# A change to a kernel

A Trainium2 kernel in raw Bass for eight cores. Each change is traced through the code before it is run; then its result is given, and at the end why.

## The inputs

From the reference program:

~~~python
D_MODEL = 1024
BATCH = 1
SEQ = 512
DEPTH = 1
HEAD_DIM = 64
H_A = 4
H_B = 4
H_C = 4
KV_C = 2
H_D = 4
N_MIXERS = 4
D_MIX = HEAD_DIM * (H_A + H_B + H_C + H_D)
N_IN = 3 * HEAD_DIM * H_A + 3 * HEAD_DIM * H_B + HEAD_DIM * (H_C + 2 * KV_C) + 3 * HEAD_DIM * H_D + H_D
DILATED_GROUPS = ((128, 1), (512, 4), (2048, 16))
BAND_BLOCK = 128
MOBA_BLOCK = 256
MOBA_TOPK = 3
MOBA_Q_CHUNK = 128
SWA_WINDOW = 128
FOX_Q_BLOCK = 128
N_BUCKETS = 32
T5_MAX_DISTANCE = 2048
N_BIAS_HEADS = H_A + H_B + H_C
D_FF = -(-(8 * D_MODEL) // (3 * 256)) * 256
EPS = 1e-6
NEG = -1e30
SCALE = HEAD_DIM ** -0.5
kernel_name = 'hybrid_parallel_heads_dilated_moba_swa_fox'
_drawn_inputs = setup_inputs
def setup_inputs(seed: int = 0) -> dict:
    key = jax.random.key(seed)
    ks = jax.random.split(key, 13)
    nrm = jax.random.normal
    return {
        'x': nrm(ks[0], (BATCH, SEQ, D_MODEL), jnp.float32),
        'norm1_g': 1.0 + 0.1 * nrm(ks[1], (DEPTH, D_MODEL), jnp.float32),
        'w_in': nrm(ks[2], (DEPTH, D_MODEL, N_IN), jnp.float32) * D_MODEL ** -0.5,
        'f_bias': 2.0 + 0.5 * nrm(ks[3], (DEPTH, H_D), jnp.float32),
        'sinks': 0.5 * nrm(ks[4], (DEPTH, H_C), jnp.float32),
        'mix_norm_g': 1.0 + 0.1 * nrm(ks[5], (DEPTH, D_MIX), jnp.float32),
        'w_out': nrm(ks[6], (DEPTH, D_MIX, D_MODEL), jnp.float32) * D_MIX ** -0.5,
        'norm2_g': 1.0 + 0.1 * nrm(ks[7], (DEPTH, D_MODEL), jnp.float32),
        'w_gate': nrm(ks[8], (DEPTH, D_MODEL, D_FF), jnp.float32) * D_MODEL ** -0.5,
        'w_up': nrm(ks[9], (DEPTH, D_MODEL, D_FF), jnp.float32) * D_MODEL ** -0.5,
        'w_down': nrm(ks[10], (DEPTH, D_FF, D_MODEL), jnp.float32) * D_FF ** -0.5,
        'rel_bias': 0.5 * nrm(ks[11], (N_BUCKETS, N_BIAS_HEADS), jnp.float32),
        'final_g': 1.0 + 0.1 * nrm(ks[12], (D_MODEL,), jnp.float32),
    }
def setup_inputs(seed=0):
    import zlib
    import numpy as np
    out = dict(_drawn_inputs(seed))
    spreads = {}
    factors = {'sinks': 8.0}
    for name, (base, spread) in spreads.items():
        noise = np.random.default_rng([zlib.crc32(name.encode()), seed]).standard_normal(out[name].shape)
        drawn = base * np.exp(spread * noise) if base else spread * noise
        out[name] = __import__('jax').numpy.asarray(drawn.astype(out[name].dtype))
    for name, factor in factors.items():
        out[name] = (out[name] * factor).astype(out[name].dtype)
    return out
~~~

## The kernel

This version passes the check below. Parts that the changes do not touch are left out, as marked.

~~~python
from contextlib import ExitStack
import numpy as np
import concourse.bass as bass
from concourse import mybir
F32 = mybir.dt.float32
F32R = mybir.dt.float32r
ALU = mybir.AluOpType
ACT = mybir.ActivationFunctionType
P = 128
CORES = 8
SEQ = 512
OWN = SEQ // CORES
D_MODEL = 1024
HEAD_DIM = 64
N_BUCKETS = 32
T5_MAX_DISTANCE = 2048
D_FF = 2816
EPS = 1e-6
NEG = -1e30
SCALE = HEAD_DIM ** -0.5
LOWEST = -3.0e38
NT = SEQ // P
NK = D_MODEL // P
FC = D_FF // P
PAIRS = 8
GROUP_D, GROUP_C, GROUP_A, GROUP_B = range(4)
MIX_AT = [768, 512, 0, 256]
Q_AT = [2048, 1536, 0, 768]
K_AT = [2304, 1792, 256, 1024]
V_AT = [2560, 1920, 512, 1280]
F_AT = 2816
GROUP_COLS = 4 * HEAD_DIM
HEADS_D = 4
V_COLS = GROUP_COLS + HEADS_D
C_KEYS = 256
ROW = SEQ + OWN
BIAS_HEADS = 12
BIAS_ROW = {GROUP_A: 0, GROUP_B: 4, GROUP_C: 8}
MASK_ROW = BIAS_HEADS
WARM_UP = 4
PIECE = 4 * V_COLS
RAW = 21
SPLIT = 4
GU = SEQ
CHUNKS = -(-D_FF // GU)
PART_ROWS = P
HALF = SEQ // 2
OVER_X, OVER_W = 2 * NT, 2 * SPLIT
BIAS_SLOTS, VALS_SLOTS = 1, 2
SLOTS = RAW + OVER_X + OVER_W + BIAS_SLOTS + VALS_SLOTS
AFTER_TILES = range(RAW, RAW + OVER_X)
AFTER_SPLITS = range(AFTER_TILES.stop, AFTER_TILES.stop + OVER_W)
AFTER_SCORES = range(AFTER_SPLITS.stop, AFTER_SPLITS.stop + BIAS_SLOTS)
AFTER_VALUES = range(AFTER_SCORES.stop, SLOTS)
SUM_COLS = 32
X_SLOTS = -(-NK * SEQ // PIECE)
PROJ_BANKS = (0, 1, 6)
FIRST_BANKS = (0, 1, 6, 2, 3, 4)
SCORE, TURN, VALUE = 2, 4, 7
def group_of(pair):
    return pair // 2
def head_of(pair, side):
    c = pair % 2
    return c + 2 * side if group_of(pair) == GROUP_C else 2 * c + side
def gu_width(c):
    return min(GU, D_FF - c * GU)
TURNED_TILES = [j + NK // 2 * high for j in range(NK // 2) for high in range(2)]
def seat_of(pair, side):
    return 1 - side if pair % 2 == 1 and group_of(pair) != GROUP_C else side
def width_of(pair):
    return C_KEYS if group_of(pair) == GROUP_C else SEQ
def pieces():
    order = [("k", GROUP_D, a) for a in range(2)] + [("v", GROUP_D, half) for half in range(2)]
    order += [("q", GROUP_D, half) for half in range(2)]
    order += [("k", GROUP_C, 0), ("v", GROUP_C, 0)]
    order += [(kind, g, part) for kind, g in (("k", GROUP_A), ("v", GROUP_A), ("k", GROUP_B), ("q", GROUP_C), ("v", GROUP_B),
                                              ("q", GROUP_A), ("q", GROUP_B)) for part in range(2)]
    order += [("out", n, 0) for n in range(PAIRS)]
    order += [("gu", c, part) for c in range(CHUNKS) for part in TURNED_TILES]
    order += [("down", f, 0) for f in range(FC)]
    return order
PIECES = pieces()
PIECE_AT = {what: p for p, what in enumerate(PIECES)}
def is_split(p):
    return PIECES[p][0] in "kv"
SPLIT_PIECES = [p for p in range(len(PIECES)) if is_split(p)]
SPLIT_AT = {p: i for i, p in enumerate(SPLIT_PIECES)}
def piece_width(what):
    if what[0] == "gu":
        return 2 * gu_width(what[1])
    return PIECE if what[:2] == ("v", GROUP_D) else NK * P
WIDTHS = [piece_width(what) for what in PIECES]
STARTS = np.concatenate([[0], np.cumsum([P * w for w in WIDTHS])]).tolist()
def plan():
# ... lines 95 to 97 left out
    def free(slot, held):
        if len(slot_of) < len(PIECES):
            slot_of.append((slot, held))
    for s in range(RAW):
        free(s, ("none",) if s < RAW - X_SLOTS else ("x",))
    def step(*what):
        events.append(what)
    def job(*what):
        jobs[what] = len(jobs)
        step(*what)
    def split(p):
        step("split", p)
        free(slot_of[p][0], ("raw", p))
    used_at = {}
    def spend(*what):
        used_at[PIECE_AT[what]] = len(used_at) + 1
    def used(p):
        if not is_split(p):
            free(slot_of[p][0], ("raw", p))
        elif SPLIT_AT[p] + SPLIT < len(SPLIT_PIECES):
            split(SPLIT_PIECES[SPLIT_AT[p] + SPLIT])
        else:
            for part in range(2):
                free(AFTER_SPLITS[part * SPLIT + SPLIT_AT[p] % SPLIT], ("split", p))
    def use(*what):
        used(PIECE_AT[what])
    def scores(g):
        step("scores", g)
        for n in (2 * g, 2 * g + 1):
            step("max", n)
    def exp(n):
        step("exp", n)
    def turn(n):
        step("turn", n)
        step("keep", n)
    def values(n):
        step("values", n)
        step("mix", n)
        if n % 2 == 1:
            step("square_mix", n // 2)
    def project_k(g, a):
        job("project_k", g, a)
        spend("k", g, a)
        step("drain_k", g, a)
        use("k", g, a)
    def project_tile(g, t):
        job("project_v", g, t)
        if t == NT - 1:
            for half in range(2):
                spend("v", g, half)
    def project_v(g, tiles):
        for t in tiles:
            project_tile(g, t)
            step("drain_v", g, t)
            if g == GROUP_B:
                for i in range(2):
                    free(AFTER_TILES[2 * t + i], ("tile", t))
            if t == NT - 1:
                for half in range(2):
                    use("v", g, half)
    def project_q(g):
        for half in range(2):
            if half == 0:
                job("project_q", g, half)
                use("q", g, half)
            else:
                step("project_q", g, half)
            spend("q", g, half)
        step("drain_q", g)
        use("q", g, 1)
    def turn_q(g):
        job("turn_q", g)
        step("drain_turned_q", g)
    def norm_mix(g):
        job("norm_mix", g)
        step("scale_mix", g)
    def turn_mix(g):
        job("turn_mix", g)
        step("drain_mix", g)
    def out(n, *halves):
        for half in halves:
            step("out", n, half)
            if half == 1:
                spend("out", n, 0)
                use("out", n, 0)
# ... lines 183 to 337 left out
def band_constants():
# ... lines 339 to 346 left out
    bands = (dist <= 128).astype(int) + (dist % 4 == 0) + (dist % 16 == 0)
    add = np.zeros((BIAS_HEADS + 1, ROW), np.float32)
    add[0:4] = np.where(causal & (bands > 0), np.log(np.maximum(bands, 1)), NEG)
    add[4:8] = np.where(causal, 0.0, NEG)
    add[8:12] = np.where(causal & (dist < 128), 0.0, NEG)
    add[MASK_ROW] = np.where(causal, 0.0, NEG)
    return onehot, add
CONSTS = {"ident": P, "flip": P, "fold": P, "ones": 1, "pick": 2 * P}
CONST_AT = dict(zip(CONSTS, np.cumsum([0] + list(CONSTS.values())).tolist()))
CONST_COLS = sum(CONSTS.values())
FULL_COLS = CONST_AT["pick"]
REST_AT = 32
PICK_ROWS = REST_AT + HEADS_D
def matrix_constants():
# ... lines 361 to 368 left out
    for pair in range(2):
        for side in range(2):
            seat = seat_of(pair, side)
            for at in (0, REST_AT):
                parts["pick"][at + head_of(pair, side), pair, seat * OWN:(seat + 1) * OWN] = 1.0
    return np.concatenate([np.asarray(parts[name], np.float32).reshape(P, -1) for name in CONSTS], axis=1)
VECTORS = {"norm1": NK, "norm2": NK, "mix": PAIRS, "sink": 2, "f_bias": 1}
VECTOR_AT = dict(zip(VECTORS, np.cumsum([0] + list(VECTORS.values())).tolist()))
def hybrid_layer(nc, x_turned, x_own, weights, vectors, consts, rel_bias, onehot, band_add, future, final_gain, out):
    EVENTS, JOBS, SLOT_OF, USED_AT = plan()
    LANDED_AT = [sum(slot == SLOT_OF[p][0] for slot, _ in SLOT_OF[2:p + 1]) for p in range(len(PIECES))]
    JOB_ORDER = list(JOBS)
    TURN_JOBS = [what for what in JOB_ORDER if what[0].startswith("turn")]
    bias_rows = nc.dram_tensor("bias_rows", (BIAS_HEADS, ROW), F32, kind="Internal")
    with ExitStack() as ctx:
        def sb(name, shape, dt=F32):
            return ctx.enter_context(nc.sbuf_tensor(name, shape, dt))
        def sem(name):
            return ctx.enter_context(nc.semaphore(name))
        raw = sb("raw", [P, RAW, PIECE])
        keys = sb("keys", [P, 4, SEQ])
        keys_c = sb("keys_c", [P, C_KEYS])
        vals = sb("vals", [P, 2, NT, V_COLS])
        vals_c = sb("vals_c", [P, C_KEYS // P, P])
        vals_c_turned = sb("vals_c_turned", [P, C_KEYS])
        q_rows = sb("q_rows", [P, P])
        q_turned = sb("q_turned", [P, PAIRS, OWN])
        bias = sb("bias", [P, 6, SEQ])
        probs = sb("probs", [P, 3, SEQ])
        probs_turned = sb("probs_turned", [P, 2, SEQ])
        mix = sb("mix", [P, PAIRS * HEAD_DIM])
        with ExitStack() as first:
            decay = first.enter_context(nc.sbuf_tensor("decay", [PICK_ROWS, SEQ], F32R))
            pick = first.enter_context(nc.sbuf_tensor("pick", [PICK_ROWS, 2 * P], F32R))
        mix_turned = sb("mix_turned", [P, PAIRS, OWN])
        unread_rows = sb("unread", [P, P + OWN])
        unread = unread_rows[:, 0:P]
# ... lines 406 to 413 left out
        z_rstd = sb("z_rstd", [P, 1])
        sink_e = sb("sink_e", [P, PAIRS])
        total_c = sb("total_c", [P, PAIRS])
        inv = sb("inv", [P, PAIRS])
        h2 = sb("h2", [P, NK, OWN])
        rstd_row = sb("rstd_row", [P, SEQ])
        gain_rows = sb("gain_rows", [P, SEQ])
        const = sb("const", [P, CONST_COLS])
        vec = sb("vec", [P, sum(VECTORS.values())])
        table = sb("table", [N_BUCKETS, BIAS_HEADS])
        minus_half = sb("minus_half", [P, NT])
        mean = sb("mean", [P, NT])
        rstd = sb("rstd", [P, NT])
        rstd_q = sb("rstd_q", [P, 1])
        top = sb("top", [P, PAIRS])
        shift = sb("shift", [P, PAIRS])
        total = sb("total", [P, PAIRS])
        def flat(t, parts, width):
            names = "abcd"[:len(t.shape) - 1]
            return t[0:parts].rearrange(f"p {' '.join(names)} -> p ({' '.join(names)})")[:, 0:width]
        keys_flat, vals_flat = flat(keys, P, 4 * SEQ), flat(vals, P, 2 * NT * V_COLS)
        squares = [bias[:, i, :] for i in range(6)] + [vals_flat[:, NT * V_COLS + i * SEQ:NT * V_COLS + (i + 1) * SEQ]
                                                       for i in range(2)]
        sums = probs[:, 2, :]
        valid = keys[:, 3, :]
        hot = flat(probs, N_BUCKETS, ROW)
        rows = flat(probs_turned, BIAS_HEADS, ROW)
        zeros = mix[0:HEADS_D, 0:SEQ]
        gain_row, future_row, ones_row = flat(keys, 1, D_MODEL), keys[0:1, 2, :], q_rows[0:1, :]
        z = keys[:, 1, :]
        x_rows = keys[:, 2, :]
        z_gained = x_rows
        y = keys[:, 3, :]
        bias_flat = flat(bias, P, 6 * SEQ)
        hidden = bias_flat[:, 0:FC * OWN].rearrange("p (f t) -> p f t", t=OWN)
        late = [buf[:, i * NK * P:(i + 1) * NK * P] for buf, parts in ((bias_flat[:, FC * OWN:], BIAS_SLOTS),
                                                                       (vals_flat, VALS_SLOTS)) for i in range(parts)]
        gu_rows = (flat(q_turned, P, SEQ), rstd_row)
        x_own_turned = h2
        unread_z = [mix[:, 0:HALF], mix[:, HALF:]]
        silu = probs[:, 1, 0:GU // P * OWN].rearrange("p (b t) -> p b t", t=OWN)
        with ExitStack() as first:
            h = first.enter_context(nc.sbuf_tensor("h", [P, NT, NK, 2, P], F32R))
            w_hi = first.enter_context(nc.sbuf_tensor("w_hi", [P, SPLIT, PIECE], F32R))
            w_lo = first.enter_context(nc.sbuf_tensor("w_lo", [P, SPLIT, PIECE], F32R))
        tile_slots = sb("tile_slots", [P, OVER_X, NK * P])
        split_slots = sb("split_slots", [P, OVER_W, PIECE])
        ps = ctx.enter_context(nc.psum_tensor("ps", [P, 8, SEQ], F32))
# ... lines 462 to 471 left out
        zeros_ready = sem("zeros_ready")
# ... lines 473 to 487 left out
        mean_ready = sem("mean_ready")
        rstd_ready = sem("rstd_ready")
        rstd_spread = sem("rstd_spread")
        rstd_kept = sem("rstd_kept")
        v_tiles_done = sem("v_tiles_done")
        turns_done = sem("turns_done")
        keys_ready = sem("keys_ready")
        vc_ready = sem("vc_ready")
        values_kept = sem("values_kept")
        q_rows_ready = sem("q_rows_ready")
        queries_ready = sem("queries_ready")
        gates_turned = sem("gates_turned")
        gate_step = sem("gate_step")
        softplus_ready = sem("softplus_ready")
        table_done = sem("table_done")
        rows_ready = sem("rows_ready")
        rows_stored = sem("rows_stored")
        bias_landed = [sem(f"bias_landed{n}") for n in range(PAIRS)]
        bias_ready = sem("bias_ready")
        scores_ready = sem("scores_ready")
        top_ready = sem("top_ready")
        shift_ready = sem("shift_ready")
        exp_ready = sem("exp_ready")
        sink_ready = sem("sink_ready")
        total_ready = sem("total_ready")
        inv_ready = sem("inv_ready")
        turned = sem("turned")
        turned_kept = sem("turned_kept")
        values_ready = sem("values_ready")
        mixed = sem("mixed")
        g_squared = sem("g_squared")
        g_rstd_ready = sem("g_rstd_ready")
        g_folded = sem("g_folded")
        g_mean_ready = sem("g_mean_ready")
        mix_scaled = sem("mix_scaled")
# ... lines 523 to 543 left out
        out_stored = sem("out_stored")
        def as_f32(ap):
            return ap.bitcast(F32)
        def constant(name, parts=P):
            return const[0:parts, CONST_AT[name]:CONST_AT[name] + CONSTS[name]]
        def vector(name, i, parts=P):
            return vec[0:parts, VECTOR_AT[name] + i:VECTOR_AT[name] + i + 1]
        def bank_of(what):
            j = JOBS[what]
            return ps[:, FIRST_BANKS[j] if j < len(FIRST_BANKS) else PROJ_BANKS[j % 3], :]
        def full(g):
            return g if g < GROUP_C else g - 1
        def keys_count(g, a):
            return {GROUP_D: 1, GROUP_C: 3, GROUP_A: 4, GROUP_B: 6}[g] + a
        def mixed_count(n):
            return sum(1 + seat_of(i, 0) for i in range(n + 1))
        def values_count(g, t):
            return {GROUP_D: 1, GROUP_C: NT + 1, GROUP_A: NT + 2, GROUP_B: 2 * NT + 2}[g] + t
        def drained(what):
            kind, g = what[0], what[1] if len(what) > 1 else 0
# ... lines 564 to 574 left out
        def done(what):
# ... lines 576 to 578 left out
            if kind.startswith("turn"):
                return turns_done, TURN_JOBS.index(what) + 1
            if kind == "project_v" and what[2] < NT - 1:
                return v_tiles_done, (NT - 1) * full(what[1]) + what[2] + 1
            last = {"project_k": ("k", *what[1:]), "project_v": ("v", what[1], 1), "project_vc": ("v", GROUP_C, 0),
# ... lines 584 to 587 left out
        def wait_bank(eng, what):
            j = JOBS[what]
            if j >= len(FIRST_BANKS):
                eng.wait_ge(*drained(JOB_ORDER[j - (3 if j >= len(FIRST_BANKS) + 3 else len(FIRST_BANKS))]))
        def wait_job(eng, what):
            eng.wait_ge(*done(what))
        def wait_split(eng, p):
            at = SPLIT_AT[p]
            eng.wait_ge(split_lo[at % SPLIT], at // SPLIT + 1)
        x_raw = [flat(raw, P, RAW * PIECE)[:, (RAW - X_SLOTS) * PIECE + k * SEQ:(RAW - X_SLOTS) * PIECE + (k + 1) * SEQ]
                 for k in range(NK)]
        def by_tiles(row):
            return row.rearrange("p (t c) -> p t c", c=P)
        def side_rows(side):
            return slice(side * OWN, (side + 1) * OWN)
        def half_cols(half):
            return slice(half * HALF, (half + 1) * HALF)
        def gate_bank(c):
            return ps[:, TURN + c % 2, 0:2 * OWN * (gu_width(c) // P)].rearrange("p (b s t) -> p b s t", s=2, t=OWN)
        def table_bank(part):
            return (VALUE, TURN + 1)[part]
        def value_bank(n):
            return ps[:, VALUE, n % 2 * HEAD_DIM:(n % 2 + 1) * HEAD_DIM]
        def y_bank(half):
            return ps[:, SCORE + half, 0:HALF]
        def turned_y_bank(half):
            return ps[:, TURN + half, 0:HALF]
        def y_done(half):
            return (out_done, 1) if half == 0 else (pieces_used, USED_AT[PIECE_AT["out", PAIRS - 1, 0]])
        def spread_bank(row):
            return ps[:, TURN + 1 if row == 0 else PROJ_BANKS[2], :]
        def z_done(half):
            return (down_done, 1) if half == 0 else (pieces_used, len(PIECES))
        def bias_of(n):
            if group_of(n) == GROUP_C:
                return bias[:, 5, n % 2 * C_KEYS:(n % 2 + 1) * C_KEYS]
            return bias[:, {GROUP_D: 0, GROUP_A: 1 + n % 2, GROUP_B: 3 + n % 2}[group_of(n)], :]
        def raw_piece(p):
            s, width = SLOT_OF[p][0], WIDTHS[p]
            if s < RAW:
                return raw[:, s, 0:width]
            if s in AFTER_TILES:
                return tile_slots[:, s - AFTER_TILES.start, 0:width]
            if s in AFTER_SPLITS:
                return split_slots[:, s - AFTER_SPLITS.start, 0:width]
            return late[s - AFTER_SCORES.start][:, 0:width]
        def wait_landed(eng, p):
            eng.wait_ge(slot_landed[SLOT_OF[p][0]], 16 * LANDED_AT[p])
        def store(eng, half):
            cols = half_cols(half)
            for side in range(2):
                eng.dma_start(out[:, side * SEQ + cols.start:side * SEQ + cols.stop], z[side_rows(side), cols])\
                    .then_inc(out_stored, 16)
        def first_half(half):
            return slice(half * NK * P // 2, (half + 1) * NK * P // 2)
        def low_part(eng, p):
            at = SPLIT_AT[p]
            eng.wait_ge(split_hi[at % SPLIT], at // SPLIT + 1)
            eng.tensor_tensor(w_lo[:, at % SPLIT, 0:WIDTHS[p]], raw_piece(p),
                              as_f32(w_hi[:, at % SPLIT, 0:WIDTHS[p]]), ALU.subtract).then_inc(split_lo[at % SPLIT], 1)
        block = ctx.enter_context(nc.Block())
        @block.sync
        def _(sp):
            def weights_of(p):
                return bass.AP(tensor=weights.tensor, offset=STARTS[p], ap=[[WIDTHS[p], P], [1, WIDTHS[p]]])
            def load(p):
                slot, held = SLOT_OF[p]
                if held[0] == "x":
                    sp.wait_ge(x_lo, NK)
                    sp.wait_ge(squared, NK)
                elif held[0] == "raw" and is_split(held[1]):
                    wait_split(sp, held[1])
                elif held[0] in ("raw", "split"):
                    sp.wait_ge(pieces_used, USED_AT[held[1]])
                elif held[0] == "tile":
                    wait_job(sp, ("project_v", GROUP_B, held[1]))
                elif held[0] == "scores":
                    sp.wait_ge(top_ready, PAIRS)
                elif held[0] == "values":
                    sp.wait_ge(values_ready, PAIRS)
                sp.dma_start(raw_piece(p), weights_of(p)).then_inc(slot_landed[slot], 16)
            def load_first(p, half):
                cols = first_half(half)
                sp.dma_start(raw_piece(p)[:, cols], weights_of(p)[:, cols]).then_inc(first_landed[p][half], 16)
            def load_x(k):
                sp.dma_start(x_raw[k], x_turned[k]).then_inc(x_landed[k], 16)
            load_first(0, 0)
            sp.dma_start(vec[:], vectors).then_inc(vec_landed, 16)
            for k in range(NK // 2):
                load_x(k)
            load_first(0, 1)
            for k in range(NK // 2, NK):
                load_x(k)
            load_first(1, 0)
            load_first(1, 1)
            load(2)
            sp.dma_start(hot, onehot).then_inc(table_landed, 16)
            sp.dma_start(table[:], rel_bias).then_inc(table_landed, 16)
            sp.dma_start(rows, band_add[0:BIAS_HEADS, :]).then_inc(table_landed, 16)
            load(3)
            sp.dma_start(const[:, 0:FULL_COLS], consts[:, 0:FULL_COLS]).then_inc(const_landed, 16)
            sp.dma_start(const[0:PICK_ROWS, FULL_COLS:], consts[0:PICK_ROWS, FULL_COLS:]).then_inc(pick_landed, 16)
            for p in range(4, 8):
                load(p)
            sp.wait_ge(rows_ready, 2)
            sp.dma_start(bias_rows.ap(), rows).then_inc(rows_stored, 16)
            for p in (8, 9, 10):
                load(p)
            for p in range(11, len(PIECES)):
                load(p)
            sp.wait_ge(z_scaled[1], 1)
            store(sp, 1)
            sp.wait_ge(out_stored, 64)
        @block.gpsimd
        def _(pool):
            def load_bias(n, side):
                g, w = group_of(n), width_of(n)
                if g == GROUP_D:
                    src = bass.AP(tensor=band_add.tensor, offset=MASK_ROW * ROW, ap=[[1, OWN], [1, w]])
                else:
                    src = bass.AP(tensor=bias_rows, offset=(BIAS_ROW[g] + head_of(n, side)) * ROW + SEQ - w, ap=[[1, OWN], [1, w]])
                pool.dma_start(bias_of(n)[side_rows(seat_of(n, side)), :], src).then_inc(bias_landed[n], 16)
            pool.memset(q_turned[:], 0.0).then_inc(zeros_ready, 1)
            pool.memset(minus_half[:], -0.5).then_inc(zeros_ready, 1)
            pool.memset(ones_row, 1.0).then_inc(zeros_ready, 1)
            pool.memset(zeros, 0.0).then_inc(zeros_ready, 1)
            pool.memset(as_f32(decay[:]), 0.0).then_inc(zeros_ready, 1)
            for e in EVENTS:
                if e[0] == "sum_squares":
                    pool.wait_ge(x_lo, NK)
                    pool.tensor_tensor(x_own_turned[:], as_f32(h[:, NT - 1, :, 0, OWN:]), as_f32(h[:, NT - 1, :, 1, OWN:]),
                                       ALU.add).then_inc(x_own_kept, 1)
                elif e[0] == "mean_squares":
                    pool.wait_ge(mean_ready, 1)
                    pool.wait_ge(zeros_ready, 2)
                    pool.tensor_tensor(rstd[:], mean[:], minus_half[:], ALU.pow).then_inc(rstd_ready, 1)
                elif e[0] == "spread_rstd":
                    pool.wait_ge(squares_added, 1)
                    pool.wait_ge(rows_stored, 16)
                    for n in range(1, PAIRS):
                        for side in range(2):
                            load_bias(n, side)
                elif e[0] == "mask_bias":
                    pool.wait_ge(future_kept, 1)
                    for n in range(1, PAIRS):
                        pool.wait_ge(bias_landed[n], 32)
                        pool.tensor_tensor(bias_of(n), bias_of(n), valid[:, SEQ - width_of(n):], ALU.add).then_inc(bias_ready, 1)
                elif e[0] == "norm_mix":
                    g = e[1]
                    pool.wait_ge(g_mean_ready, g + 1)
                    pool.tensor_tensor(g_rstd[:, g:g + 1], g_mean[:, g:g + 1], minus_half[:, 0:1],
                                       ALU.pow).then_inc(g_rstd_ready, 1)
                elif e[0] == "norm_y":
                    pool.wait_ge(y_mean_ready, 1)
                    pool.tensor_tensor(y_rstd[:], y_mean[:], minus_half[:, 0:1], ALU.pow).then_inc(y_rstd_ready, 1)
                elif e[0] == "finish":
                    pool.wait_ge(z_mean_ready, 1)
                    pool.tensor_tensor(z_rstd[:], z_mean[:], minus_half[:, 0:1], ALU.pow).then_inc(z_rstd_ready, 1)
        @block.scalar
        def _(act):
            act.dma_start(future_row, bass.AP(tensor=future.tensor, offset=0, ap=[[SEQ, 1], [1, SEQ]])).then_inc(row_landed, 16)
            act.dma_start(gain_row, bass.AP(tensor=final_gain.tensor, offset=0, ap=[[D_MODEL, 1], [1, D_MODEL]])).then_inc(row_landed, 16)
            for e in EVENTS:
                if e[0] == "split":
# ... lines 752 to 758 left out
                    _, p, half = e
                    cols = first_half(half)
                    act.wait_ge(first_landed[p][half], 16)
                    act.activation(w_hi[:, p, cols], raw_piece(p)[:, cols], ACT.Copy)\
                        .then_inc(first_hi[p] if half == 0 else split_hi[p], 1)
                elif e[0] == "split_x":
                    k = e[1]
                    act.wait_ge(x_landed[k], 16)
                    act.wait_ge(vec_landed, 16)
                    act.activation(h[:, :, k, 0, :], by_tiles(x_raw[k]), ACT.Copy, scale=vector("norm1", k)).then_inc(x_hi, 1)
                elif e[0] == "square_x":
                    k = e[1]
                    act.activation(squares[k], x_raw[k], ACT.Square).then_inc(squared, 1)
                elif e[0] == "sum_squares":
                    act.wait_ge(squares_added, 1)
                    act.activation(sums, ps[:, TURN + 1, :], ACT.Copy).then_inc(sums_kept, 1)
                elif e[0] == "spread_rstd":
                    act.wait_ge(rstd_spread, 1)
                    act.activation(rstd_row[:], ps[:, VALUE, :], ACT.Copy).then_inc(rstd_kept, 1)
                    act.activation(rstd_q[:], ps[:, TURN + 1, 0:1], ACT.Copy, scale=SCALE).then_inc(rstd_kept, 1)
                elif e[0] == "drain_v":
                    _, g, t = e
                    what, cols = ("project_v", g, t), V_COLS if g == GROUP_D else GROUP_COLS
                    wait_job(act, what)
                    act.wait_ge(rstd_ready, 1)
                    if g == GROUP_B:
                        act.wait_ge(values_ready, 2)
                    v = act.activation(vals[:, full(g) % 2, t, 0:cols], bank_of(what)[:, 0:cols], ACT.Copy, scale=rstd[:, t:t + 1])
                    v.then_inc(values_kept, 1)
                elif e[0] == "drain_turned_vc":
                    wait_job(act, ("turn_vc",))
# ... lines 790 to 801 left out
                elif e[0] == "softplus":
                    act.wait_ge(gate_step, 2)
                    act.activation(probs[0:4, 1, :], probs[0:4, 1, :], ACT.Exp, scale=-1.0).then_inc(softplus_ready, 1)
                    act.wait_ge(softplus_ready, 1)
                    act.activation(probs[0:4, 1, :], probs[0:4, 1, :], ACT.Ln, bias=1.0).then_inc(softplus_ready, 1)
                elif e[0] == "exp":
                    n = e[1]
                    act.wait_ge(shift_ready, n + 1)
                    s = probs[:, n % 3, 0:width_of(n)]
                    act.activation(s, s, ACT.Exp, bias=shift[:, n:n + 1], accum_out=total[:, n:n + 1]).then_inc(exp_ready, 1)
                    if group_of(n) == GROUP_C:
                        act.activation(sink_e[:, n:n + 1], vector("sink", n % 2), ACT.Exp,
                                       bias=shift[:, n:n + 1]).then_inc(sink_ready, 1)
                elif e[0] == "keep":
                    n = e[1]
                    act.wait_ge(turned, n + 1)
                    if n >= 2:
                        act.wait_ge(values_ready, n - 1)
                    act.activation(probs_turned[:, n % 2, 0:width_of(n)], ps[:, TURN + n % 2, 0:width_of(n)],
                                   ACT.Copy).then_inc(turned_kept, 1)
                elif e[0] == "mix":
# ... lines 823 to 825 left out
                    at = slice(n * HEAD_DIM, (n + 1) * HEAD_DIM)
                    if seat_of(n, 0) == 0:
                        act.activation(mix[:, at], value_bank(n), ACT.Copy, scale=inv[:, n:n + 1]).then_inc(mixed, 1)
                    else:
                        for side in range(2):
                            act.activation(mix[side_rows(side), at], value_bank(n)[side_rows(side), :], ACT.Copy,
                                           scale=inv[side_rows(1 - side), n:n + 1]).then_inc(mixed, 1)
                elif e[0] == "square_mix":
                    g = e[1]
# ... lines 835 to 837 left out
                elif e[0] == "load_x_rows":
                    act.wait_ge(scores_ready, 5)
                    for side in range(2):
                        act.dma_start(x_rows[side_rows(side), :], x_own[:, side * SEQ:(side + 1) * SEQ]).then_inc(x_rows_landed, 16)
                elif e[0] == "drain_mix":
                    g = e[1]
# ... lines 844 to 865 left out
                    act.activation(silu[:, 0:blocks, :], gate_bank(c)[:, :, 0, :], ACT.Silu).then_inc(silu_ready, 1)
                elif e[0] == "square_z":
                    half = e[1]
                    act.wait_ge(*z_done(half))
                    act.activation(unread_z[half], y_bank(half), ACT.Square,
                                   accum_out=z_squares[:, half:half + 1]).then_inc(z_squared, 1)
                elif e[0] == "finish":
                    act.wait_ge(z_gain_ready, 1)
                    act.wait_ge(z_rstd_ready, 1)
                    cols = half_cols(0)
                    act.activation(z[:, cols], z_gained[:, cols], ACT.Copy, scale=z_rstd[:]).then_inc(z_scaled[0], 1)
                    act.wait_ge(z_scaled[0], 1)
                    store(act, 0)
        @block.vector
        def _(dve):
            z_gate, soft, log_f, c_sum = (probs[0:4, k, :] for k in (0, 1, 2, 0))
            dve.wait_ge(rows_spread, 1)
            dve.tensor_copy(valid, spread_bank(0)).then_inc(future_kept, 1)
            for e in EVENTS:
                if e[0] == "split":
                    low_part(dve, e[1])
                elif e[0] == "split_first":
                    _, p, half = e
                    cols = first_half(half)
                    dve.wait_ge(first_hi[p] if half == 0 else split_hi[p], 1)
                    dve.tensor_tensor(w_lo[:, p, cols], raw_piece(p)[:, cols], as_f32(w_hi[:, p, cols]), ALU.subtract)\
                        .then_inc(first_lo[p] if half == 0 else split_lo[p], 1)
                elif e[0] == "split_x":
                    k = e[1]
                    dve.wait_ge(x_hi, k + 1)
                    dve.scalar_tensor_tensor(h[:, :, k, 1, :], by_tiles(x_raw[k]), vector("norm1", k), as_f32(h[:, :, k, 0, :]), ALU.mult,
                                             ALU.subtract).then_inc(x_lo, 1)
                elif e[0] == "keep_gain":
                    dve.wait_ge(rows_spread, 2)
                    dve.tensor_copy(gain_rows[:], spread_bank(1)).then_inc(gain_kept, 1)
                elif e[0] == "mean_squares":
                    dve.wait_ge(sums_turned, 1)
                    dve.tensor_scalar(mean[:], ps[:, VALUE, 0:NT], 1.0 / (SUM_COLS * D_MODEL), EPS, ALU.mult, ALU.add).then_inc(mean_ready, 1)
                elif e[0] == "drain_k":
                    _, g, a = e
                    what = ("project_k", g, a)
                    wait_job(dve, what)
                    dve.wait_ge(rstd_kept, 1)
                    if g == GROUP_C:
                        ins = dve.tensor_tensor(keys_c[:], bank_of(what)[:, 0:C_KEYS], rstd_row[:, SEQ - C_KEYS:], ALU.mult)
                    else:
                        if g == GROUP_A and a == 1:
                            dve.wait_ge(bias_ready, 7)
                        elif g == GROUP_B:
                            dve.wait_ge(scores_ready, 2)
                        ins = dve.tensor_tensor(keys[:, 2 * (full(g) % 2) + a, :], bank_of(what), rstd_row[:], ALU.mult)
                    ins.then_inc(keys_ready, 1)
                elif e[0] == "drain_vc":
                    wait_job(dve, ("project_vc",))
                    v = dve.tensor_tensor(vals_c_turned[:], bank_of(("project_vc",))[:, 0:C_KEYS], rstd_row[:, SEQ - C_KEYS:],
                                          ALU.mult)
                    v.then_inc(vc_ready, 1)
                elif e[0] == "drain_turned_q":
                    g = e[1]
                    what = ("turn_q", g)
                    wait_job(dve, what)
                    dve.tensor_copy(q_turned[:, 2 * g:2 * g + 2, :],
                                    bank_of(what)[:, 0:2 * OWN].rearrange("p (a c) -> p a c", c=OWN)).then_inc(queries_ready, 1)
                elif e[0] == "gates":
                    dve.wait_ge(gates_turned, 1)
                    dve.tensor_scalar(z_gate, ps[0:4, TURN, :], vector("f_bias", 0, 4), None, ALU.add).then_inc(gate_step, 1)
                    dve.wait_ge(gate_step, 1)
                    dve.scalar_tensor_tensor(soft, z_gate, -1.0, z_gate, ALU.mult, ALU.max).then_inc(gate_step, 1)
                    dve.wait_ge(pick_landed, 16)
                    dve.tensor_copy(pick[:], constant("pick", PICK_ROWS)).then_inc(pick_ready, 1)
                elif e[0] == "decay":
                    dve.wait_ge(softplus_ready, 2)
                    dve.scalar_tensor_tensor(log_f, z_gate, 0.0, soft, ALU.min, ALU.subtract).then_inc(gate_step, 1)
                    dve.wait_ge(zeros_ready, 5)
                    dve.wait_ge(gate_step, 3)
                    dve.tensor_tensor_scan(c_sum, log_f, zeros, 0.0, ALU.add, ALU.add).then_inc(gate_step, 1)
                    dve.wait_ge(gate_step, 4)
                    high, rest = decay[0:HEADS_D, :], decay[REST_AT:PICK_ROWS, :]
                    dve.tensor_scalar(high, c_sum, -1.0, None, ALU.mult).then_inc(gate_step, 1)
                    dve.wait_ge(gate_step, 5)
                    dve.scalar_tensor_tensor(rest, c_sum, -1.0, as_f32(high), ALU.mult, ALU.subtract).then_inc(gate_step, 1)
                elif e[0] == "table":
                    for part, (at, width) in enumerate(((0, SEQ), (SEQ, ROW - SEQ))):
                        dve.wait_ge(table_done, part + 1)
                        dve.tensor_tensor(rows[:, at:at + width], ps[0:BIAS_HEADS, table_bank(part), 0:width],
                                          rows[:, at:at + width], ALU.add).then_inc(rows_ready, 1)
                elif e[0] == "max":
                    n = e[1]
                    w = width_of(n)
                    dve.wait_ge(scores_ready, n + 1)
                    dve.wait_ge(bias_ready, max(n, 1))
                    if n >= 3:
                        dve.wait_ge(turned, n - 2)
                    least = vector("sink", n % 2) if group_of(n) == GROUP_C else LOWEST
                    dve.tensor_tensor_reduce(probs[:, n % 3, 0:w], ps[:, SCORE + n % 2, 0:w], bias_of(n), 1.0, least, ALU.add,
                                             ALU.max, top[:, n:n + 1]).then_inc(top_ready, 1)
                    dve.wait_ge(top_ready, n + 1)
                    dve.tensor_scalar(shift[:, n:n + 1], top[:, n:n + 1], -1.0, None, ALU.mult).then_inc(shift_ready, 1)
                elif e[0] == "turn":
                    n = e[1]
                    dve.wait_ge(exp_ready, n + 1)
                    sums = total
                    if group_of(n) == GROUP_C:
                        dve.wait_ge(sink_ready, n % 2 + 1)
                        dve.tensor_tensor(total_c[:, n:n + 1], total[:, n:n + 1], sink_e[:, n:n + 1],
                                          ALU.add).then_inc(total_ready, 1)
                        dve.wait_ge(total_ready, n % 2 + 1)
                        sums = total_c
                    dve.reciprocal(inv[:, n:n + 1], sums[:, n:n + 1]).then_inc(inv_ready, 1)
                elif e[0] == "norm_mix":
                    g = e[1]
                    wait_job(dve, e)
                    dve.tensor_scalar(g_mean[:, g:g + 1], bank_of(e)[:, 0:1], 1.0 / GROUP_COLS, EPS, ALU.mult,
                                      ALU.add).then_inc(g_mean_ready, 1)
                elif e[0] == "scale_mix":
                    g = e[1]
# ... lines 982 to 984 left out
                elif e[0] == "keep_y":
# ... lines 986 to 988 left out
                    dve.wait_ge(*y_done(half))
                    dve.tensor_tensor(y[:, cols], y_bank(half), x_rows[:, cols], ALU.add).then_inc(y_kept, 1)
                elif e == ("turn_y", 1):
                    gain = vec[:, VECTOR_AT["norm2"]:VECTOR_AT["norm2"] + NK].rearrange("p (h j) -> p j h", h=2)[:, HALF // P:, :]
# ... lines 993 to 996 left out
                elif e[0] == "norm_y":
                    dve.wait_ge(y_folded, 1)
                    dve.tensor_scalar(y_mean[:], ps[:, VALUE, 0:1], 1.0 / D_MODEL, EPS, ALU.mult, ALU.add).then_inc(y_mean_ready, 1)
                elif e[0] == "drain_gu":
                    c = e[1]
# ... lines 1002 to 1008 left out
                elif e[0] == "gate":
# ... lines 1010 to 1012 left out
                    dve.tensor_tensor(hidden[:, f:f + blocks, :], gate_bank(c)[:, :, 1, :], silu[:, 0:blocks, :],
                                      ALU.mult).then_inc(hidden_ready, 1)
                elif e[0] == "square_z" and e[1] == 0:
                    cols = half_cols(0)
                    dve.wait_ge(z_squared, 1)
                    dve.tensor_tensor(z_gained[:, cols], y_bank(0), gain_rows[:, cols], ALU.mult).then_inc(z_gain_ready, 1)
                elif e[0] == "finish":
                    cols = half_cols(1)
                    dve.wait_ge(z_folded, 1)
                    dve.tensor_scalar(z_mean[:], ps[:, VALUE, 1:2], 1.0 / D_MODEL, EPS, ALU.mult, ALU.add).then_inc(z_mean_ready, 1)
                    dve.wait_ge(z_rstd_ready, 1)
                    dve.scalar_tensor_tensor(z[:, cols], y_bank(1), z_rstd[:], gain_rows[:, cols], ALU.mult,
                                             ALU.mult).then_inc(z_scaled[1], 1)
        @block.tensor
        def _(pe):
            ident, ones, flip, fold = (constant(name) for name in ("ident", "ones", "flip", "fold"))
# ... lines 1029 to 1034 left out
            for side in range(2):
                mm = pe.matmul(spread_bank(1)[side_rows(side), :], ones_row[:, 0:OWN], gain_row[:, side * SEQ:(side + 1) * SEQ],
                               start=True, stop=True)
            mm.then_inc(rows_spread, 1)
            def weight(p, at, width):
                return tuple(w[:, SPLIT_AT[p] % SPLIT, at:at + width] for w in (w_hi, w_lo))
            def thrice(bank, a, b, first, last):
                pe.matmul(bank, a[0], b[0], start=first, stop=False)
                pe.matmul(bank, a[0], b[1], start=False, stop=False)
                return pe.matmul(bank, a[1], b[0], start=False, stop=last)
            def own_rows(bank, rows, low, high, start, stop):
                pe.matmul(bank[side_rows(0), :], rows, low, start=start, stop=stop)
                return pe.matmul(bank[side_rows(1), :], rows, high, start=start, stop=stop)
            def rows_of(k, t, end=None):
                tiles = t if end is None else slice(t, end)
                return h[:, tiles, k, 0, :], h[:, tiles, k, 1, :]
# ... lines 1051 to 1064 left out
            for e in EVENTS:
# ... lines 1066 to 1079 left out
                elif e[0] == "spread_rstd":
                    pe.wait_ge(rstd_ready, 1)
                    for t in range(NT):
                        pe.transpose(ps[:, VALUE, t * P:(t + 1) * P], rstd[:, t:t + 1].broadcast_to([P, P]), ident)
# ... lines 1084 to 1141 left out
                elif e[0] == "table":
                    pe.wait_ge(table_landed, 48)
                    pe.wait_ge(future_kept, 1)
                    for part, (at, width) in enumerate(((0, SEQ), (SEQ, ROW - SEQ))):
                        pe.matmul(ps[0:BIAS_HEADS, table_bank(part), 0:width], table[:], hot[:, at:at + width], start=True,
                                  stop=True).then_inc(table_done, 1)
                elif e[0] == "scores":
                    g = e[1]
# ... lines 1150 to 1211 left out
                elif e[0] == "out":
# ... lines 1213 to 1216 left out
                    if n == 0:
                        pe.wait_ge(top_ready, PAIRS - 1 + half)
                    w = raw_piece(p)
                    mm = own_rows(y_bank(half), mix_turned[:, n, :], w[:, cols], w[:, SEQ + cols.start:SEQ + cols.stop], n == 0,
# ... lines 1221 to 1225 left out
                elif e[0] == "turn_y":
                    half = e[1]
                    pe.wait_ge(y_kept, half + 1)
                    pe.wait_ge(turned_kept, PAIRS)
                    for b in range(HALF // P):
                        block = slice(b * P, (b + 1) * P)
                        mm = pe.transpose(turned_y_bank(half)[:, block], y[:, half_cols(half)][:, block], ident)
                    mm.then_inc(y_turned, 1)
                elif e[0] == "norm_y":
                    pe.wait_ge(y_squared, 2)
                    pe.wait_ge(mixed, mixed_count(PAIRS - 1))
                    for half in range(2):
                        mm = pe.matmul(ps[:, VALUE, 0:1], fold, y_squares[:, half:half + 1], start=half == 0, stop=half == 1)
# ... lines 1239 to 1277 left out
    def tiles(w):
        return w.reshape(-1, P, w.shape[1]).transpose(1, 0, 2).reshape(P, -1)
    def heads(at, g, picked):
        return np.concatenate([w_in[:, at[g] + i * HEAD_DIM:at[g] + (i + 1) * HEAD_DIM] for i in picked], axis=1)
    def pair_heads(pair):
        return [head_of(pair, side) for side in range(2)]
    laid = []
    for kind, at, part in PIECES:
# ... lines 1286 to 1308 left out
def kernel(x, norm1_g, w_in, f_bias, sinks, mix_norm_g, w_out, norm2_g, w_gate, w_up, w_down, rel_bias, final_g):
# ... lines 1310 to 1314 left out
    onehot, band_add = band_constants()
# ... lines 1316 to 1338 left out
    args = [nc.dram_tensor(name, a.shape, mybir.dt.from_np(a.dtype), kind="ExternalInput").ap()
            for name, a in per_core[0].items()]
    out = nc.dram_tensor("out", (OWN, D_MODEL), F32, kind="ExternalOutput").ap()
# ... lines 1342 to 1345 left out
~~~

## The check

Each version is built for the chip and then run in the instruction-level simulator with its race detector on. The run must end, and the outputs must be finite and agree with the reference within bounds. A version can fail by a data race, a semaphore race, a deadlock, NaN or inf, wrong values, a read of memory that it has not written, or a refusal by the build. The simulator fills memory that was never written with NaN and refuses most reads of bytes that still belong to an earlier tile.

## Change 1, to the kernel above

~~~diff
--- before.py
+++ after.py
@@ -57,6 +57,7 @@
 PROJ_BANKS = (0, 1, 6)
 FIRST_BANKS = (0, 1, 6, 2, 3, 4)
 SCORE, TURN, VALUE = 2, 4, 7
+BAND = 32
 def group_of(pair):
     return pair // 2
 def head_of(pair, side):
@@ -434,8 +435,8 @@
         keys_flat, vals_flat = flat(keys, P, 4 * SEQ), flat(vals, P, 2 * NT * V_COLS)
         squares = [bias[:, i, :] for i in range(6)] + [vals_flat[:, NT * V_COLS + i * SEQ:NT * V_COLS + (i + 1) * SEQ]
                                                        for i in range(2)]
-        sums = probs[:, 2, :]
-        valid = keys[:, 3, :]
+        sums = probs[:, 1, :]
+        valid = probs[:, 2, :]
         hot = flat(probs, N_BUCKETS, ROW)
         rows = flat(probs_turned, BIAS_HEADS, ROW)
         zeros = mix[0:HEADS_D, 0:SEQ]
@@ -504,6 +505,8 @@
         rows_stored = sem("rows_stored")
         bias_landed = [sem(f"bias_landed{n}") for n in range(PAIRS)]
         bias_ready = sem("bias_ready")
+        mask_spread = sem("mask_spread")
+        bands_spread = sem("bands_spread")
         scores_ready = sem("scores_ready")
         top_ready = sem("top_ready")
         shift_ready = sem("shift_ready")
@@ -702,11 +705,11 @@
         def _(pool):
             def load_bias(n, side):
                 g, w = group_of(n), width_of(n)
-                if g == GROUP_D:
-                    src = bass.AP(tensor=band_add.tensor, offset=MASK_ROW * ROW, ap=[[1, OWN], [1, w]])
-                else:
-                    src = bass.AP(tensor=bias_rows, offset=(BIAS_ROW[g] + head_of(n, side)) * ROW + SEQ - w, ap=[[1, OWN], [1, w]])
-                pool.dma_start(bias_of(n)[side_rows(seat_of(n, side)), :], src).then_inc(bias_landed[n], 16)
+                at, seat = (BIAS_ROW[g] + head_of(n, side)) * ROW + SEQ - w, seat_of(n, side) * OWN
+                pool.dma_start(bias_of(n)[seat:seat + BAND, :],
+                               bass.AP(tensor=bias_rows, offset=at, ap=[[1, BAND], [1, w]])).then_inc(bias_landed[n], 16)
+                pool.dma_start(bias_of(n)[seat + BAND:seat + OWN, w - BAND:],
+                               bass.AP(tensor=bias_rows, offset=at + w, ap=[[1, BAND], [1, BAND]])).then_inc(bias_landed[n], 16)
             pool.memset(q_turned[:], 0.0).then_inc(zeros_ready, 1)
             pool.memset(minus_half[:], -0.5).then_inc(zeros_ready, 1)
             pool.memset(ones_row, 1.0).then_inc(zeros_ready, 1)
@@ -724,14 +727,30 @@
                 elif e[0] == "spread_rstd":
                     pool.wait_ge(squares_added, 1)
                     pool.wait_ge(rows_stored, 16)
-                    for n in range(1, PAIRS):
+                    pool.dma_start(bias_of(1)[side_rows(0), :], bass.AP(tensor=band_add.tensor, offset=MASK_ROW * ROW,
+                                                                        ap=[[1, OWN], [1, SEQ]])).then_inc(bias_landed[1], 16)
+                    for n in range(2, PAIRS):
                         for side in range(2):
                             load_bias(n, side)
                 elif e[0] == "mask_bias":
                     pool.wait_ge(future_kept, 1)
-                    for n in range(1, PAIRS):
-                        pool.wait_ge(bias_landed[n], 32)
-                        pool.tensor_tensor(bias_of(n), bias_of(n), valid[:, SEQ - width_of(n):], ALU.add).then_inc(bias_ready, 1)
+                    mask = bias_of(1)
+                    pool.wait_ge(bias_landed[1], 16)
+                    pool.wait_ge(rstd_ready, 1)
+                    pool.tensor_tensor(mask[side_rows(1), :], mask[side_rows(0), :], valid[side_rows(0), :], ALU.add)\
+                        .then_inc(mask_spread, 1)
+                    pool.wait_ge(mask_spread, 1)
+                    pool.tensor_tensor(mask[side_rows(0), :], mask[side_rows(0), :], valid[side_rows(0), :], ALU.add)\
+                        .then_inc(bias_ready, 1)
+                    for n in range(2, PAIRS):
+                        band, w = bias_of(n), width_of(n)
+                        pool.wait_ge(bias_landed[n], 64)
+                        pool.wait_ge(bias_ready, n - 1)
+                        for seat in (0, OWN):
+                            pool.tensor_copy(band[seat + BAND:seat + OWN, 0:w - BAND], band[seat:seat + BAND, BAND:])\
+                                .then_inc(bands_spread, 1)
+                        pool.wait_ge(bands_spread, 2 * (n - 1))
+                        pool.tensor_tensor(band, band, valid[:, SEQ - w:], ALU.add).then_inc(bias_ready, 1)
                 elif e[0] == "norm_mix":
                     g = e[1]
                     pool.wait_ge(g_mean_ready, g + 1)
@@ -771,6 +790,7 @@
                     act.activation(squares[k], x_raw[k], ACT.Square).then_inc(squared, 1)
                 elif e[0] == "sum_squares":
                     act.wait_ge(squares_added, 1)
+                    act.wait_ge(table_done, 2)
                     act.activation(sums, ps[:, TURN + 1, :], ACT.Copy).then_inc(sums_kept, 1)
                 elif e[0] == "spread_rstd":
                     act.wait_ge(rstd_spread, 1)
@@ -878,7 +898,7 @@
                     store(act, 0)
         @block.vector
         def _(dve):
-            z_gate, soft, log_f, c_sum = (probs[0:4, k, :] for k in (0, 1, 2, 0))
+            z_gate, soft, log_f, c_sum = (probs[0:4, k, :] for k in (0, 1, 1, 0))
             dve.wait_ge(rows_spread, 1)
             dve.tensor_copy(valid, spread_bank(0)).then_inc(future_kept, 1)
             for e in EVENTS:
@@ -909,9 +929,7 @@
                     if g == GROUP_C:
                         ins = dve.tensor_tensor(keys_c[:], bank_of(what)[:, 0:C_KEYS], rstd_row[:, SEQ - C_KEYS:], ALU.mult)
                     else:
-                        if g == GROUP_A and a == 1:
-                            dve.wait_ge(bias_ready, 7)
-                        elif g == GROUP_B:
+                        if g == GROUP_B:
                             dve.wait_ge(scores_ready, 2)
                         ins = dve.tensor_tensor(keys[:, 2 * (full(g) % 2) + a, :], bank_of(what), rstd_row[:], ALU.mult)
                     ins.then_inc(keys_ready, 1)
@@ -953,7 +971,7 @@
                     n = e[1]
                     w = width_of(n)
                     dve.wait_ge(scores_ready, n + 1)
-                    dve.wait_ge(bias_ready, max(n, 1))
+                    dve.wait_ge(bias_ready, PAIRS - 1 if n >= 2 else 1)
                     if n >= 3:
                         dve.wait_ge(turned, n - 2)
                     least = vector("sink", n % 2) if group_of(n) == GROUP_C else LOWEST
~~~

### Trace

1. The hunks in order.
- `BAND = 32` is added.
- `sums` moves from probs[:,2,:] to probs[:,1,:]; `valid` moves from keys[:,3,:] to probs[:,2,:].
- Semaphores `mask_spread` and `bands_spread` are added.
- `load_bias` issues two DMAs per side: rows seat..seat+31 at full width, and rows seat+32..seat+63 in the last 32 columns only.
- Pool `spread_rstd` loads the D mask into rows 0-63 of bias_of(1), then loads n = 2..7. Pool `mask_bias` spreads the mask to rows 64-127, copies the bands and adds `valid`.
- ACT `sum_squares` waits table_done 2.
- `log_f` becomes probs[0:4,1,:], the same bytes as `soft`.
- `drain_k` loses the bias_ready 7 wait for group A, a = 1.
- `max` waits bias_ready 7 for n >= 2.

2. Band addresses. Formerly row i, column j held source element at+i+j, for i in 0..63. Now rows 0..31 hold at+i+j directly. Row 32+i, column j must hold at+32+i+j. The copy `band[seat + BAND:seat + OWN, 0:w - BAND]` from `band[seat:seat + BAND, BAND:]` supplies element i, j+32, which is at+i+j+32. For the last columns j = w-32+m the required element is at+w+i+m, and the second DMA starts at `at + w`. The highest index within a row is SEQ+31+31 = 574, below ROW = 576. For w = 256 (n = 2, 3) the same algebra holds inside each 256-column half of bias[:,5,:]. Every byte of the band is written.

3. Counts. n = 1 has one DMA, with a wait of 16. n = 2..7 have two sides times two DMAs, 4*16 = 64, all on their own bias_landed[n]. The wait is for the full total, which the Trainium skill requires before data counts as landed. bands_spread: n = 2 waits 2, n = 4 waits 6, n = 7 waits 12, two per trip from one queue. bias_ready: one from the mask, one from each n, seven in all. n = 2 waits 1 and n = 7 waits 6, each already issued earlier on Pool, so no self-block.

4. Do Pool's eight cores race across partitions? The Trainium skill's GPSIMD page says consecutive Pool instructions are no barrier when another core wrote the partitions. The spread writes rows 64-127 from rows 0-63; the following in-place add on rows 0-63 comes after `pool.wait_ge(mask_spread, 1)`, so the unmasked rows are not overwritten while still being read. The full-height band add follows `pool.wait_ge(bands_spread, 2 * (n - 1))`. Copies go 0→32 and 64→96 with 32 partitions each; the two-input spread has both inputs starting at partition 0 and its output at 64. All operands lie in SBUF and are float32, with no PSUM operand.

5. Does side 1 get the right mask? Group D formerly read the same MASK_ROW source for both seats. `valid` comes from `spread_bank(0)`, filled from the single-row future_row and ones_row; the exact matmul is left out, but a product of one row of ones with one row gives equal partitions. Rows 64-127 become mask+valid, as before.

6. Who used bias[:,0,:] rows 64-127 before Pool's write? squares[0] did; Pool's `wait_ge(squares_added, 1)` in spread_rstd precedes the write. The added rstd_ready wait names a semaphore that Pool itself raises in mean_squares. PE's spread_rstd waits rstd_ready, so mean_squares precedes spread_rstd in EVENTS, and spread_rstd must precede mask_bias, since its DMAs feed mask_bias. The wait is already met.

7. `hot` is flat(probs, 32, 576): row 0 and columns 0-63 of row 1. `valid` in row 2 is clear of it. `sums` in row 1 overlaps it in 64 columns of partitions 0-31. PE's table matmuls read `hot`, and part 1 covers those columns; ACT now waits table_done 2, so the overwrite comes after the read.

8. Could that wait deadlock, with PE held on sums_kept before its table event? The event list is left out here. The table writes banks VALUE and TURN+1 after waiting only table_landed and future_kept. Were it between the squares matmuls and ACT's copy, it would overwrite TURN+1 unread. After PE's sum transposes it would write VALUE with no wait for DVE's read of mean or ACT's read of rstd_row. The passing code is only consistent with the table ahead of the sums. Its inputs are SP DMAs that wait on nothing, and future_kept comes from DVE's first instruction. No cycle follows.

9. Row 1 afterwards. DVE writes `soft` in gates; PE's read of `sums` must be over. DVE waited sums_turned in mean_squares, and the gates come from the projected D values, which follow. ACT's Exp and Ln work in place under gate_step 2 and softplus_ready. In decay, `scalar_tensor_tensor(log_f, z_gate, 0.0, soft, ...)` now has out equal to in1 with identical elements. It follows softplus_ready 2 and needs no later copy of soft. The scan waits gate_step 3, and DVE then waits gate_step 4, so max(1) cannot overwrite row 1 before the scan has read it.

10. Row 2 lifetime. DVE writes `valid` first. The old writers of row 2 were sums and log_f, both moved. The next writer is max(2), and its line is now `bias_ready, PAIRS - 1 if n >= 2 else 1`, so all seven adds are finished. max(0) writes row 0 and max(1) row 1, needing only bias_ready 1, whose add follows both mask writes to bias[:,0,:].

11. Does the removed wait leave a hole? group A has full(2) = 1, so a = 1 writes keys[:,3,:], formerly `valid`. gain_row spans keys rows 0-1 and future_row row 2 of partition 0, so no early reader of row 3 remains. Reuse of probs_turned after the bias_rows store is still covered: keep(0) follows max(0), which waits bias_ready 1, and Pool waited rows_stored 16 before that.

12. Can max(2) waiting for 7 block a cycle? Pool's seven adds lie in one event and need only future_kept, bias_landed and its own counters, none of which awaits a score. The old A drain likewise needed all seven.

13. Two new semaphores and no new buffers add no space. No fault was found. The riskiest new access is `valid` in probs row 2, closed by max(2) waiting bias_ready 7; next is `sums` over `hot`, closed by table_done 2, with its event order inferred from bank use. The forecast is a pass.

Verdict before the run: it passes the check (chance of passing: 88 in 100).

### Result

The version passed the check. It also gave the right result on a Trainium2 chip.

## Why change 1 passed

A near version failed with a data race:

~~~text
RaceCondition: Serialization hazard (Pool instruction with Q7 core 4 writing SBUF partitions 64-79 then Pool instruction with Q7 core 0 writing SBUF partitions 64-79): the earlier instruction is Pool instruction #12 and engine Pool is only synchronized with Pool instructions through #7 when the current instruction issues; two Q7 cores both reading, or both writing, the same 16 SBUF partitions at the same time can corrupt data and hang the Pool engine (seen on trn2 hardware). Make the Pool engine wait for the earlier instruction's completion before it issues the current one.
Earlier instruction:
[cut]
~~~

From that version to this one:

~~~diff
--- before.py
+++ after.py
@@ -737,4 +737,5 @@
                     mask = bias_of(1)
                     pool.wait_ge(bias_landed[1], 16)
+                    pool.wait_ge(rstd_ready, 1)
                     pool.tensor_tensor(mask[side_rows(1), :], mask[side_rows(0), :], valid[side_rows(0), :], ALU.add)\
                         .then_inc(mask_spread, 1)
@@ -745,4 +746,5 @@
                         band, w = bias_of(n), width_of(n)
                         pool.wait_ge(bias_landed[n], 64)
+                        pool.wait_ge(bias_ready, n - 1)
                         for seat in (0, OWN):
                             pool.tensor_copy(band[seat + BAND:seat + OWN, 0:w - BAND], band[seat:seat + BAND, BAND:])\
~~~

The place most easily broken is the order between Pool instructions whose operands start at different partitions. The message's rule: two Q7 cores must not both read, or both write, the same 16 partitions without a completion wait. In a Pool compute instruction the cores count from the operand's start partition.

`mask[side_rows(1), :]` starts at 64, so core 0 writes 64-79. An earlier full-height Pool write has core 4 there; likely that is the `ALU.pow` writing `rstd[:]` (the cut message names no tensor). `squares_added`, `rows_stored`, `future_kept` and `bias_landed[1]` do not wait for it; the message puts Pool's synchronization at #7, the earlier instruction at #12. The added `pool.wait_ge(rstd_ready, 1)` supplies that completion.

The copies pose the same question. At n = 2 the `[seat + BAND:seat + OWN]` output starts at 32, so core 0 writes 32-47, which core 2 wrote in the preceding add over rows 0-63; from n = 3 the preceding add is full height. `pool.wait_ge(bias_ready, n - 1)` orders each; leaving out only this wait was not run. `mask_spread` and `bands_spread` cover the remaining changes of start that put different cores on the same partitions. The near run shows the race the first wait prevents.

The trace in hindsight. Step 4 came nearest: it asked about the cores, and `mask_spread` and `bands_spread` do close the reads and the adds, but it tested only overwritten data, not two cores both reading or both writing the same partitions. Step 6 is false where it says of the rstd_ready wait "The wait is already met": event order shows only that the pow was issued earlier, and the near run without this wait found Pool synchronized only through #7, with the conflicting write at #12. Step 3 read the bias_ready wait only as no self-block. Step 8's event order, and steps 6 and 9 in part, rest on left-out lines; the pass settles the deadlock doubt for the simulator, and the right result on a chip is also reported.

To carry over. When consecutive Pool compute instructions change start partition, map each operand's Q7 cores from its own start and find a completion wait between any two that put different cores on the same 16 partitions, even where they touch different tensors.
